# A change to a kernel

A Trainium2 kernel in raw Bass. Each change is traced through the code before it is run; then its result is given, and at the end why.

## The inputs

From the reference program:

~~~python
D_MODEL = 1024
BATCH = 1
SEQ = 256
DEPTH = 1
HEAD_DIM = 64
MIX_WIDTH = D_MODEL
A_WIDTH = MIX_WIDTH // 2
B_WIDTH = MIX_WIDTH - A_WIDTH
A_HEADS = A_WIDTH // HEAD_DIM
B_HEADS = B_WIDTH // (2 * HEAD_DIM)
DIL_PATTERNS = ((128, 1), (512, 4), (2048, 16))
BAND_BLOCK = 128
Q_BLOCK = 128
N_EXPERTS = 32
TOP_K = 4
D_FF = D_MODEL
SWIGLU_LIMIT = 7.0
SWIGLU_ALPHA = 1.702
MOE_BLOCK = 128
RMS_EPS = 1e-6
ATTN_SCALE = HEAD_DIM ** -0.5
IN_SIZES = (A_WIDTH, A_WIDTH, A_WIDTH, B_WIDTH, B_WIDTH, B_WIDTH)
IN_WIDTH = sum(IN_SIZES)
IN_SPLITS = tuple(int(v) for v in np.cumsum(IN_SIZES)[:-1])
DEPTH_2 = 2
GRID_W = 64
CTX_LEN = 256
N_Q_HEADS = 8
N_KV_HEADS = 2
GQA_GROUP = N_Q_HEADS // N_KV_HEADS
HEAD_DIM_2 = 128
ATTN_WIDTH = N_Q_HEADS * HEAD_DIM_2
KV_WIDTH = N_KV_HEADS * HEAD_DIM_2
ROPE_THETA = 10000.0
ROPE_FREQS = HEAD_DIM_2 // 4
ATTN_SCALE_2 = 1.0 / math.sqrt(HEAD_DIM_2)
GMLP_WIDTH = D_MODEL
GMLP_GROUPS = 4
GMLP_GROUP_DIM = GMLP_WIDTH // GMLP_GROUPS
def setup_inputs(seed=0):
    out = dict(first_inputs(seed))
    for name, value in second_inputs(seed + 1).items():
        if name != "x":
            out[name + "_2"] = value
    return out
def setup_inputs(seed=0):
    import zlib
    import numpy as np
    out = dict(_drawn_inputs(seed))
    spreads = {}
    factors = {'norm1_g': 2.817,
     'a_q_norm_g': 8.0,
     'a_k_norm_g': 8.0,
     'b_q_norm_g': 5.135,
     'b_k_norm_g': 4.755,
     'lambda_q1': 8.0,
     'lambda_q2': 2.914,
     'diff_norm_g': 4.555,
     'b_router': 4.59,
     'b_gate_up': 8.0,
     'b_down': 8.0,
     'ctx_2': 3.116,
     'q_norm_g_2': 8.0,
     'k_norm_g_2': 8.0,
     'conv_b_2': 7.909,
     'conv_norm_b_2': 8.0}
    for name, (base, spread) in spreads.items():
        noise = np.random.default_rng([zlib.crc32(name.encode()), seed]).standard_normal(out[name].shape)
        drawn = base * np.exp(spread * noise) if base else spread * noise
        out[name] = jnp.asarray(drawn.astype(out[name].dtype))
    for name, factor in factors.items():
        out[name] = (out[name] * factor).astype(out[name].dtype)
    return out
~~~

## The kernel

This version passes the check below. Parts that the changes do not touch are left out, as marked.

~~~python
from contextlib import ExitStack, contextmanager
import numpy as np
import concourse.bass as bass
from concourse import mybir
F32 = mybir.dt.float32
I32 = mybir.dt.int32
U32 = mybir.dt.uint32
ALU = mybir.AluOpType
ACT = mybir.ActivationFunctionType
AX = mybir.AxisListType.X
P = 128
D = 1024
KD = D // P
SEQ = 256
TT = SEQ // P
# ... lines 16 to 31 left out
MODW = 384
MOD1 = 6 * D // MODW
MODF = MODW // P
EARLY = 6
# ... lines 36 to 84 left out
def _place():
# ... lines 86 to 88 left out
    after = {("cg", 0): [("h", 3)], ("gu", 0): [("turn", 5)], ("qkv", 4): [("turn", 0)], ("qkv", 5): [("turn", 2)],
             ("out", "gmlp", 0): [("sv", 3)], ("out", "attn", 0): [("avg", H2 - 1)], ("out", "conv", 0): [("var",)],
             ("h", 0): [], ("mu",): [("out", "gmlp", 3)], ("var",): [("mu",)], ("bc", 0): [("out", "attn", 3)], ("bc", 1): [("bc", 0)],
             ("wo", 3): [("bc", 1)]}
# ... lines 93 to 102 left out
    place, done, n = {}, {}, 0
# ... lines 104 to 192 left out
    held, before = {}, {}
    for c in range(CH["total"]):
        s = place_of(c)[0]
        before[c] = held.get(s)
# ... lines 197 to 221 left out
CST = {}
def _cst():
    c = 0
    for name, n in (("ident", 128), ("ones", 128), ("tri", 128), ("iota", 2 * CAP), ("iotae", NE), ("index", 1), ("lane", 1), ("fold", 32), ("pairsel", 2), ("cos", 128),
# ... lines 226 to 232 left out
class Signals:
# ... lines 234 to 237 left out
    def sem(self, name):
        if name not in self.sems:
            self.sems[name] = self.ctx.enter_context(self.nc.semaphore(name))
        return self.sems[name]
    def mark(self, name, *keys, inc=1):
        name = self.prefix + name
        self.count[name] = self.count.get(name, 0) + inc
        for key in keys:
            assert (self.prefix, key) not in self.marks, key
            self.marks[self.prefix, key] = (name, self.count[name], self.tag)
        return self.sem(name), inc
    def at(self, key, lag=0):
        found = self.known.get((self.prefix, key)) or self.known.get(("", key))
        if found is None:
            assert not self.known, key
            return self.sem("unknown"), 1
        name, v, tag = found
        step, trips = self.per.get((tag, name), (0, 1))
        if tag is not None and tag == self.tag:
            v -= lag * step
            assert v >= 1, (key, v)
            return self.sem(name), self.i * step + v
        return self.sem(name), v + step * (trips - 1)
    def last(self, name):
        name = self.prefix + name
        if self.tag is None:
            return self.sem(name), self.count[name]
        return self.sem(name), self.i * self.per.get((self.tag, name), (1, 1))[0] + self.count[name]
# ... lines 266 to 278 left out
def build(nc, args, known, per):
    stream, mods_d, mods2_d, cols_d, rows_d, cst_d, x_d, ctx_d, ws_d, wr_d, bd_d, bgu_d, out_d = args
    with ExitStack() as ctx:
        def sb(name, shape, dt=F32):
            return ctx.enter_context(nc.sbuf_tensor(name, shape, dt))
# ... lines 284 to 286 left out
        cst = sb("cst", [P, CST["total"]])
# ... lines 288 to 292 left out
        cond = sb("cond", [P, 24])
# ... lines 294 to 301 left out
        ps = ctx.enter_context(nc.psum_tensor("ps", [P, 8, 512], F32))
# ... lines 303 to 305 left out
        K = Signals(nc, ctx, known, per)
        mark, at, last = K.mark, K.at, K.last
        landed = [K.sem(f"weights_landed{s}") for s in range(RING + 1)]
        inputs_stored = K.sem("input_rows_stored")
        inputs_came = [K.sem(f"input_rows_came{s}") for s in range(2)]
        upper_came = K.sem("upper_input_rows_came")
        gains_stored = K.sem("gain_rows_stored")
        gains_spread = K.sem("gain_rows_spread")
        SPREAD = {(0, 0): 1, (0, 1): 3, (1, 0): 4, (1, 1): 5}
        rows_stored = K.sem("expert_rows_stored")
        rows_came = [K.sem(f"expert_rows_came{s}") for s in range(4)]
        shared_landed = K.sem("shared_modulation_landed")
        spare_landed = [K.sem(f"spare_weights_landed{s}") for s in range(len(SPARE))]
# ... lines 319 to 324 stand in the diff
            ap = area[:, off:off + n]
            if len(shape) == 2:
                ap = ap.rearrange("p (a b) -> p a b", a=shape[0])
            if len(shape) == 3:
                ap = ap.rearrange("p (a b c) -> p a b c", a=shape[0], b=shape[1])
            return ap
        stat_at = {}
        stat_n = [0]
        def stat(key, n=1):
            if isinstance(key, tuple) and key[-1] in ("ms", "rt", "rstd"):
                key = key[:-1] + ("ssq",)
            if key not in stat_at:
                stat_at[key] = stat_n[0]
                stat_n[0] += n
                assert stat_n[0] <= NSTAT, stat_n
            return stats[:, stat_at[key]:stat_at[key] + n]
        def col(name, i=0, n=1):
            return cols[:, COL[name] + i:COL[name] + i + n]
        def con(name, n, off=0):
            return cst[:, CST[name] + off:CST[name] + off + n]
        ident, ones = con("ident", P), con("ones", P)
        B1 = 2048
        xn1 = v(B1, TT, D)
# ... lines 348 to 385 left out
        came = [v(at_, D) for at_ in (25088, 26112, 18880, 19904)]
# ... lines 387 to 398 left out
        selw = v(12800, TT, WIDE)
        extra = v(25088, 4, 512)
        iotaw = v(B1 + 13269, WIDE)
        dgy = v(B1 + 2048, KD, P)
        gate2b = v(B1 + 3072, D)
# ... lines 404 to 409 stand in the diff
            return v(B1 + 14336 if g == EARLY - 1 else MODW * (g % EARLY if g < EARLY else g - EARLY), MODW)
        condb = v(B1 + 4096, KD, 64)
        pairb = [v(B1 + 4608, 512), v(B1 + 7168, 512)] * 2 + [v(29184, 512), v(29696, 512)] * 2
        part2 = v(B1 + 15808, MODC, MODC * P)
        part2t = v(B1 + 16320, 2 * MODC * P)
        folded = rows[:, 0:256].rearrange("p (g r f s) -> p g r f s", g=2, r=4, f=MODG * MODC)
        mods2 = v(25088, KD, MODC * P)
        spare = [v(at_, 4, 512) for at_ in (25088, 27136, 15808, 18880)]
# ... lines 418 to 473 left out
        def tokens_of(l, i, t):
            n = SEQ // 2 if l else SEQ
            at_ = t if l or second(i) else 1 - t
            return slice(n * at_, n * at_ + n)
        def quarter(l, i, t, part):
            if second(i):
                return hid[:, 8 * FF2[i % 4][1] + 4 * part:8 * FF2[i % 4][1] + 4 * part + 4, tokens_of(l, i, t)]
            return hT[:, 4 * part:4 * part + 4, tokens_of(l, i, t)]
# ... lines 482 to 494 left out
        def ends(l, i, t, o):
            if second(i):
                n = 1 if l else TT
                at_ = 512 * FF2[i % 4][0] + 256 * o
                return yb[:, n * t:n * t + n, at_:at_ + 256]
# ... lines 500 to 503 left out
        condv = cond[:, 8:24].rearrange("p (s k) -> p k s", s=2)
        xn1v = v(B1, KD, SEQ)
        spill_landed = [K.sem(f"spill_weights_landed{s}") for s in range(SPILL_RING)]
# ... lines 507 to 523 left out
        def _(pe):
            mm = nc.tensor.matmul
            nxt = {"folds": 0, "acc": 0, "aux": 0, "side": 0, "all": 0}
            banks = {"acc": (0, 1, 2, 3), "aux": (4, 5, 6, 7), "side": (2, 3), "folds": (1,), "all": tuple(range(8))}
            def claim(pool, key):
                if pool == "context":
                    b = 4
                elif pool == "context_second":
                    b = 6
                elif pool == "context_aux":
                    b = 5
                else:
                    b = banks[pool][nxt[pool] % len(banks[pool])]
                    nxt[pool] += 1
                if b in users:
                    pe.wait_ge(*at(("drained", users[b])))
                users[b] = key
                bank_of[key] = b
                return b
            def chunk(c):
                if c > K.asked:
                    pe.wait_ge(*landing_of(c))
                    K.asked = c
# ... lines 547 to 552 left out
            def features(first, kgs, rhs, n, key, j0=0, nb=4, ready=None):
                for j in range(nb):
                    b = claim("acc", (key, j0 + j))
# ... lines 556 to 562 left out
            def tokens(first, kgs, lhs, tiles, key, ready=None, then=None):
                for t in range(tiles):
                    b = claim("acc", (key, t))
                    for k in range(4 * kgs):
                        if ready and t == 0:
                            pe.wait_ge(*at(ready[k]))
                        w = chunk(first + k // 4)
                        i = mm(ps[:, b, :], lhs(k, t), w[:, k % 4, :], start=(k == 0), stop=(k == 4 * kgs - 1))
# ... lines 571 to 576 stand in the diff
                    for j in range(MODF):
                        f = MODF * m + j
                        i = mm(ps[:, b, f:f + 1], part1(g)[:, j * P:(j + 1) * P], ones[:, 0:1], start=True, stop=True)
                i.then_inc(*mark("modulation_full", ("full", key)))
            def turn(src, key, n, ready, first=0):
                b = claim("aux", key)
                for r in ready:
                    pe.wait_ge(*at(r))
# ... lines 585 to 592 stand in the diff
                for t in range(TT):
                    c0 = (0, 512, 1536, 2048)[m]
                    turn(lambda j: proj[:, t, c0 + j * P:c0 + (j + 1) * P], ("qk", m, t), 4, [("qkn", m)])
            for g in range(3):
                tokens(CH["w_in"] + 2 * g, 2, lambda k, t: hT1[:, k, t * P:(t + 1) * P], TT, ("proj", g),
# ... lines 598 to 600 left out
            def later_products():
                for g in range(3, 6):
                    for t in range(TT):
                        key = (("proj", g), t)
                        b = claim("side", key)
# ... lines 606 to 612 left out
            def pair_products():
                for n in range(PAIRG + PAIRL):
                    b = claim("side", ("pair", n))
# ... lines 616 to 629 left out
            def fold_pair(n):
                if n <= PAIRG:
                    b = claim("aux" if n < PAIRG else "folds", ("pairs", n))
# ... lines 633 to 638 left out
                i.then_inc(*mark("modulation_full", ("full", ("pairs", n))))
            def head(key, q, k, hp, lo):
                b = claim("acc", key)
# ... lines 642 to 649 left out
            def weigh(key, vcol, n, between):
                turn(lambda j: sbuf_p[:, key[1] % 2, j * P:(j + 1) * P], ("pt",) + key, 3, [("prob",) + key])
                between()
                b = claim("aux", ("o",) + key)
# ... lines 654 to 660 left out
            banks["acc"] = (0, 1)
# ... lines 662 to 672 left out
            for h in range(B_HEADS + 1):
# ... lines 674 to 678 left out
                if h:
                    weigh(("B", h - 1), 2560 + P * (h - 1), P, lambda: pair_rows(rows_))
                    close_sums(("ada", h), FOLDS[h - 1], claim("aux", ("ada", h)))
# ... lines 682 to 684 left out
            banks["acc"] = (0, 1, 2, 3)
# ... lines 686 to 695 left out
            for k in range(KD):
                turn(lambda t: xn1[:, t, k * P:(k + 1) * P], ("h2", k), TT, ["xn2"])
            b = claim("aux", "logits")
# ... lines 699 to 825 left out
            def expert_chunk(e, ci, wait_it):
# ... lines 827 to 832 left out
                if wait_it:
                    base = 16 * (2 * NE * (K.spill_pass) + ci // SPILL_RING + 1)
                    pe.wait_ge(spill_landed[ci % SPILL_RING], K.i * 32 + base)
# ... lines 836 to 940 left out
            def expert(tag, e, before, scattered, weighed, sums, work):
# ... lines 942 to 973 left out
                if sums and sums_at(e):
# ... lines 975 to 980 left out
                    i.then_inc(*mark("modulation_full", (tag, "sums")))
# ... lines 982 to 996 left out
            def ending(tag, done):
                for t in range(TT):
                    pe.wait_ge(*at((done, "y")))
                    pe.wait_ge(*at((done, "y+", 1) if t == 0 else (("end", tag), "y+", 0)))
# ... lines 1001 to 1037 left out
            for l in range(LAYERS):
# ... lines 1039 to 1124 left out
                def feature_sum(which):
                    b = claim("aux", (L, which))
                    pe.wait_ge(*at((L, "tiles_added", which, KD - 1)))
                    mm(ps[:, b, 0:N], ones, totals_over[which], start=True, stop=True).then_inc(*mark("mixed_full", ("full", (L, which))))
                def later_sums(g, part=None):
                    key = ("sums", g) if part is None else ("sums", g, part)
                    n = MODG * MODC
                    lo, hi = (0, n) if part is None else (n // 2 * part, n // 2 * part + n // 2)
                    b = claim("aux" if part == 0 or g > MODS // MODG else "all", key)
                    pe.wait_ge(*at(("folded_half" if part == 0 else "folded", g)))
# ... lines 1135 to 1137 left out
                    i.then_inc(*mark("modulation_full", ("full", key)))
# ... lines 1139 to 1146 left out
                def parts(c, key, halves, between):
                    bs = [claim("acc", (key, j)) for j in range(4)]
                    for n, (lo, hi) in enumerate(halves):
# ... lines 1150 to 1159 left out
                def mixed(t, g):
                    b = claim("acc", ((L, "wo", g), t))
# ... lines 1162 to 1179 left out
                def product(i, p):
                    n = N if l == 0 else P
                    first, last_ = not second(i) or i % 2 == 0, group(i) == i
                    key = (L, "part", group(i), p)
                    b = claim("all", key) if first else bank_of[key]
# ... lines 1185 to 1231 left out
        def _(dve):
            V = nc.vector
            TS, TT_, STT = V.tensor_scalar, V.tensor_tensor, V.scalar_tensor_tensor
            def B(key):
                return bank_of[key]
            def rstd_of(key, n, width):
# ... lines 1238 to 1253 stand in the diff
                    dve.wait_ge(*last("partial_steps"))
                    STT(acc, w[:, k], cond[:, k:k + 1], acc, ALU.mult, ALU.add).then_inc(*mark("partial_steps", *([("part", g)] if k == KD - 1 else [])))
                    yield
            def whole_sums(g):
                for _ in partial_sums(g):
                    pass
            def take_mod(key, f0, n):
                dve.wait_ge(*at(("full", key)))
                TT_(mod[:, f0:f0 + n], ps[:, B(key), 0:n], col("b_ada", f0, n), ALU.add).then_inc(*mark("vector_steps", ("drained", key)))
                dve.wait_ge(*last("vector_steps"))
# ... lines 1264 to 1273 stand in the diff
            dve.wait_ge(*last("vector_steps"))
            def modulate(name, A, sh):
                for k in range(KD):
                    dve.wait_ge(*at(("full", (name, k))))
# ... lines 1278 to 1304 left out
            def head_norms(m):
                r = rstd_of(("qk", m), 16, HD1)
                for t in range(TT):
                    i = TT_(heads(m, t), heads(m, t), r[:, 8 * t:8 * t + 8].unsqueeze(2).to_broadcast([P, 8, HD1]), ALU.mult)
                i.then_inc(*mark("normed", ("qkn", m)))
# ... lines 1310 to 1325 left out
            for s in range(2):
                V.tensor_copy(condb[:, :, 32 * s:32 * s + 32], cond[:, 8 + 8 * s:16 + 8 * s].unsqueeze(2).to_broadcast([P, KD, 32])).then_inc(*mark("vector_steps", *(["condb"] if s else [])))
# ... lines 1328 to 1349 left out
            for h in range(A_HEADS + 1):
# ... lines 1351 to 1353 left out
                if h < A_HEADS:
# ... lines 1355 to 1361 left out
                    V.reciprocal(stat((("A", h), "rden"), 2), stat((("A", h), "den"), 2)).then_inc(*mark("vector_steps"))
# ... lines 1363 to 1384 left out
                V.tensor_copy(ov, ps[:, B(key), 0:256].rearrange("p (t d) -> p t d", t=TT)).then_inc(*mark("vector_steps", ("drained", key)))
# ... lines 1386 to 1391 left out
            for h in range(B_HEADS + 1):
# ... lines 1393 to 1396 left out
                if h < B_HEADS:
                    for c in range(2):
                        dve.wait_ge(*at(("exp", ("B", h, c))))
                        V.reciprocal(stat(("B", h, c, "rd"), 2), stat((("B", h, c), "den"), 2)).then_inc(*mark("vector_steps"))
# ... lines 1401 to 1426 left out
            i.then_inc(*mark("normed", "oB"))
# ... lines 1428 to 1434 left out
            for t in range(TT):
                for g in range(2):
                    dve.wait_ge(*at(("full", ("mixT", t, g))))
                    xs = x[:, t, 512 * g:512 * g + 512]
                    TT_(xs, xs, ps[:, B(("mixT", t, g)), :], ALU.add).then_inc(*mark("x_updated", ("drained", ("mixT", t, g)), *(["x1"] if t == 1 and g == 1 else [])))
# ... lines 1440 to 1442 left out
            i.then_inc(*mark("normed", "xn2"))
# ... lines 1444 to 1453 left out
                V.tensor_copy(idxf[:, t, :], idx[:, t, :]).then_inc(*mark("vector_steps"))
# ... lines 1455 to 1457 left out
            for t in range(TT):
                dve.wait_ge(*at(("gexp", t)))
                V.reciprocal(stat(("gr", t)), stat(("gsum", t))).then_inc(*mark("vector_steps"))
# ... lines 1461 to 1484 left out
                V.tensor_copy(gate[:, 0:NE, t], gpick[:, t, :]).then_inc(*mark("vector_steps"))
# ... lines 1486 to 1500 left out
                V.tensor_reduce(moved_, temp, AX, ALU.add).then_inc(*mark("vector_steps"))
# ... lines 1502 to 1508 left out
                V.tensor_copy(table[:, LASTB, :], moved_).then_inc(*mark("vector_steps"))
# ... lines 1510 to 1537 left out
                V.tensor_copy(order[:, 0:NE], others).then_inc(*mark("vector_steps"))
# ... lines 1539 to 1554 left out
                V.tensor_copy(iotaw[:, 0:CAP], iot[:, 0:CAP]).then_inc(*mark("vector_steps"))
# ... lines 1556 to 1558 left out
            def normalise(L, norm, t, ready):
# ... lines 1560 to 1562 left out
                TS(dst, src, r, None, ALU.mult).then_inc(*mark("normed", (L, ready, t)))
# ... lines 1564 to 1589 left out
            def modulation_steps(m, w, part2, part2t):
                conds = 2 if m < MODS + MODG else 1
                for k in range(KD):
                    for s in range(conds):
                        c = cond[:, 8 + 8 * s + k:9 + 8 * s + k]
                        acc = part2[:, s]
# ... lines 1596 to 1642 left out
            def context_heavy(step):
                kind, i = step[0], step[-1]
                key = ("C",) + step
                if kind in ("gate", "wo") or step == ("qkv", 1):
                    if step == ("wo", 3):
                        r = rstd_of(("C", "y"), TT, D)
                        dve.wait_ge(*at(("drained", ("C", "bc", 1))))
                        for t in range(TT):
                            STT(yc[:, t, :], yc[:, t, :], r[:, t:t + 1], bcc, ALU.mult, ALU.mult).then_inc(*mark("vector_steps"))
                            dve.wait_ge(*last("vector_steps"))
                            TT_(ctxr[:, t, :], ctxr[:, t, :], yc[:, t, :], ALU.add).then_inc(*mark("x_updated", ("L0", "x1", TT + t)))
# ... lines 1654 to 1665 left out
                if kind in ("gu", "gv"):
# ... lines 1667 to 1675 left out
                    if step == ("gv", 3):
# ... lines 1677 to 1681 left out
                        j.then_inc(*mark("normed", ("C", "gvn")))
                if kind == "qkv":
# ... lines 1684 to 1693 left out
                    TT_(heads_(tqc[:, i % 4]), heads_(tbc), rows[:, g0:g0 + P].unsqueeze(1).to_broadcast([P, 4, P]), ALU.mult).then_inc(*mark("normed", ("drained", key)))
# ... lines 1695 to 1712 left out
            def context_light(step):
# ... lines 1714 to 1732 left out
                if kind == "score":
                    V.tensor_reduce(stat(("C", "nm"), TT), pairs(ps[:, b, :]), AX, ALU.max, negate=True).then_inc(*mark("maxima_ready", ("C", "nm", i)))
                    dve.wait_ge(*at(("drained", key)))
                    V.reciprocal(stat(("C", "rd"), TT), stat(("C", "den"), TT)).then_inc(*mark("vector_steps"))
# ... lines 1737 to 1753 left out
                if kind == "var":
                    TS(rsc, ps[:, b, 0:SEQ], 1.0 / D, EPS, ALU.mult, ALU.add).then_inc(*mark("vector_steps", ("drained", key), ("ms", ("C", "cvn"))))
                    dve.wait_ge(*at(("root", ("C", "cvn"))))
                    V.reciprocal(rsc, rsc).then_inc(*mark("vector_steps"))
# ... lines 1758 to 1782 left out
                V.tensor_reduce(at_slot, at_row, AX, ALU.add).then_inc(*mark("vector_steps"))
# ... lines 1784 to 1911 left out
            V.tensor_reduce(onehot[:, 0:NE], ident.rearrange("p (r e) -> p e r", e=NE), AX, ALU.add).then_inc(*mark("vector_steps"))
# ... lines 1913 to 1952 left out
            V.tensor_copy(stat("done"), flag[:, 0:1]).then_inc(*mark("x_updated", *[("x2", t) for t in range(TT)]))
            def coefficients(l, parts):
                dve.wait_ge(*last("modulation_read"))
                for part in parts:
# ... lines 1957 to 1961 left out
                    for s in range(conds):
                        for scale, gain, at_ in ((8, "mix_pre", 0), (32, "ffn_pre", 2)):
                            if f0 <= scale < f1:
                                STT(aff[:, at_ + s], modb[:, s, scale:scale + 8], 1.0, col((gain, l), 0, 8), ALU.add, ALU.mult).then_inc(*mark("vector_steps"))
                                dve.wait_ge(*last("vector_steps"))
                        for gate_, gain, at_ in ((16, "mix_post", 4), (40, "ffn_post", 6)):
                            if f0 <= gate_ < f1:
                                TT_(aff[:, at_ + s], modb[:, s, gate_:gate_ + 8], col((gain, l), 0, 8), ALU.mult).then_inc(*mark("vector_steps", ("gain", l, at_ // 2 - 2, s)))
# ... lines 1970 to 1979 left out
            for l in range(LAYERS):
# ... lines 1981 to 2059 left out
                i.then_inc(*mark("normed", (L, "gvn")))
# ... lines 2061 to 2090 left out
                def head_norm(g, t):
# ... lines 2092 to 2115 left out
                    if t >= TT:
                        TT_(hv(dst), hv(qn), gb, ALU.mult).then_inc(*mark("normed", ready))
                    else:
# ... lines 2119 to 2129 left out
                        TT_(dst, dst, scr[:, 3, 0:w_], ALU.add).then_inc(*mark("normed", ready))
                    dve.wait_ge(*last("normed"))
# ... lines 2132 to 2141 left out
                for n in range(len(units)):
                    if n < len(units):
# ... lines 2144 to 2149 left out
                        for t in range(TT):
                            dve.wait_ge(*at(("drained", (key, "s", t))))
                            V.reciprocal(stat(("rden", t)), stat(("den", n % 2, t))).then_inc(*mark("vector_steps"))
# ... lines 2153 to 2186 left out
                V.reciprocal(scr[:, 1, 0:N], scr[:, 1, 0:N]).then_inc(*mark("vector_steps"))
                dve.wait_ge(*last("vector_steps"))
                for k in range(KD):
                    TT_(cv[:, k, 0:N], cv[:, k, 0:N], scr[:, 1, 0:N], ALU.mult).then_inc(*mark("vector_steps"))
                    dve.wait_ge(*last("vector_steps"))
                    TS(cv[:, k, 0:N], cv[:, k, 0:N], col(("conv_g", l), k), col(("conv_nb", l), k), ALU.mult, ALU.add).then_inc(*mark("normed", (L, "cvz", k)))
# ... lines 2193 to 2270 left out
                def taken(i, p):
                    dve.wait_ge(*at((L, "made", i, p)))
                    return like(l, i, ps[:, B((L, "part", i, p)), :])
# ... lines 2274 to 2276 left out
                def free(i, p):
                    return "drained", (L, "part", i, p)
                def sum_of(i):
                    return like(l, i, partial[GROUPS.index(i) % 2])
                def onto(i, t, o, part, *keys, op=ALU.add):
                    dst = ends(l, i, t, o)
                    if second(i) and i > 8:
                        plus(dst, dst, part, *keys[:1], op=op)
                        plus(dst, dst, sum_of(i), *keys[1:])
                    else:
                        plus(dst, sum_of(i), part, *keys, op=op)
                def combine_first(i):
                    part = taken(i, 2)
                    dve.wait_ge(*at((L, "first", i)))
                    onto(i, 0, 0, part, free(i, 2), (L, "ended", i, 0, 0))
# ... lines 2292 to 2346 left out
        def _(act):
# ... lines 2348 to 2351 left out
            for dst, src, name in ((cols[:, 0:head], cols_d[:, 0:head], "cols"), (x[:, :, :], x_d, "x"),
                                   (cst[:, 0:tri], cst_d[:, 0:tri], "cst")):
                act.dma_start(dst, src).then_inc(*mark("load_" + name, name, inc=16))
            def sumsq(key, tiles, junk, ready=()):
                for r in ready:
                    act.wait_ge(*at(r))
                for t, src in enumerate(tiles):
# ... lines 2359 to 2361 left out
                root(key, len(tiles))
            def root(key, n):
                act.wait_ge(*at(("ms", key)))
                A(stat((key, "rt"), n), stat((key, "ms"), n), ACT.Sqrt).then_inc(*mark("roots_ready", ("root", key)))
            act.wait_ge(*at("cols"))
# ... lines 2367 to 2372 stand in the diff
                                   (wr[:, :, :], wr_d, "wr"), (bdn[0:NE, :], bd_d, "bdn"), (ws[:, :, :, :], ws_d, "ws")):
                act.dma_start(dst, src).then_inc(*mark("load_" + name, name, inc=16))
            act.wait_ge(*at("ldot"))
            A(stat("lexp", 2), stat("ldot", 2), ACT.Exp).then_inc(*mark("exps_ready", "lexp"))
            def copied(g, t):
                act.wait_ge(*at(("full", (("proj", g), t))))
                A(proj[:, t, 512 * g:512 * g + 512], ps[:, B((("proj", g), t)), :], ACT.Identity).then_inc(*mark("products_copied", ("drained", (("proj", g), t))))
# ... lines 2380 to 2385 left out
            def turned_prob(n):
# ... lines 2387 to 2390 left out
                A(sbuf_pt[:, key[1] % 2], ps[:, B(("pt",) + key), 0:384], ACT.Identity).then_inc(*mark("turned_copied", ("drained", ("pt",) + key)))
# ... lines 2392 to 2405 left out
            for h in range(B_HEADS):
# ... lines 2407 to 2419 left out
                A(pairb[h], ps[:, B(("pair", h)), :], ACT.Identity).then_inc(*mark("products_copied", ("drained", ("pair", h))))
            turned_prob(A_HEADS + B_HEADS - 1)
            root("oB", 8)
            act.wait_ge(*at(("full", ("ada", B_HEADS))))
            act.dma_start(ctxr[:, :, :], ctx_d).then_inc(*mark("load_ctx", "ctx", inc=16))
            sumsq("x2", [x[:, t, :] for t in range(TT)], junk1b, ["x1"])
            def pair_sums(n):
                act.wait_ge(*at(("full", ("pair", n))))
                act.wait_ge(*at(("full", ("pairs", n - 2)) if n > PAIRG + 1 else ("part", MOD1 - 1)))
                A(pairb[n], ps[:, B(("pair", n)), :], ACT.Identity).then_inc(*mark("products_copied", ("drained", ("pair", n))))
# ... lines 2430 to 2433 left out
            act.wait_ge(*at("x1"))
            for n in range(4):
                act.dma_start(bgu[NE * n:NE * n + NE, :], bgu_d[:, 512 * n:512 * n + 512]).then_inc(*mark("load_bgu", *(["bgu"] if n == 3 else []), inc=16))
            for t in range(TT):
                for g in range(2):
                    act.wait_ge(*at(("full", ("h2t", t, g))))
                    A(xn1[:, t, 512 * g:512 * g + 512], ps[:, B(("h2t", t, g)), :], ACT.Identity).then_inc(*mark("turned_copied", ("drained", ("h2t", t, g))))
                    act.wait_ge(*last("turned_copied"))
                    act.dma_start(rows_h[SEQ * g + P * t:SEQ * g + P * t + P, :], xn1[:, t, 512 * g:512 * g + 512]).then_inc(inputs_stored, 16)
            for n in range(PAIRG + 1, PAIRG + PAIRL):
                pair_sums(n)
            def totals_begin(t):
                for g in range(2):
                    act.wait_ge(*at(("full", ("bias", t, g))))
                    A(yacc[:, t, 512 * g:512 * g + 512], ps[:, B(("bias", t, g)), :], ACT.Identity).then_inc(*mark("products_copied", ("drained", ("bias", t, g))))
# ... lines 2449 to 2454 left out
            def context_heavy(step):
# ... lines 2456 to 2466 left out
                if kind in ("gu", "gv"):
                    A(tbc, ps[:, b, :], ACT.Square).then_inc(*mark("squares_ready", ("sq", key)))
                    act.wait_ge(*at(("cub", key)))
                    A(tbc, tbc, ACT.Sigmoid, scale=GELU_C).then_inc(*mark("sigmoids", ("gs", key)))
# ... lines 2471 to 2479 left out
                if step == ("qkv", 1):
                    A(vb[:, TT:2 * TT, :], pairs(ps[:, b, :]), ACT.Identity).then_inc(*mark("values_ready", ("drained", key)))
# ... lines 2482 to 2486 left out
                if kind == "wo":
                    A(yc[:, :, SEQ * i:SEQ * i + SEQ], pairs(ps[:, b, :]), ACT.Identity).then_inc(*mark("products_copied", ("drained", key)))
# ... lines 2489 to 2491 left out
            def context_light(step):
# ... lines 2493 to 2519 left out
                if kind == "turn":
                    dst = kT[:, :, SEQ:2 * SEQ] if i == 0 else qTc[:, 2 * (i - 2):2 * (i - 2) + 2, :]
                    A(dst, pairs(ps[:, b, :]), ACT.Identity).then_inc(*mark("turned_copied", ("drained", key)))
                if kind == "prob":
                    A(ptc, pairs(ps[:, b, :]), ACT.Identity).then_inc(*mark("turned_copied", ("drained", key)))
                if kind == "avg":
                    A(qTc[:, i, :], ps[:, b, 0:SEQ], ACT.Identity).then_inc(*mark("heads_read", ("drained", key)))
                if kind == "bc":
                    A(bcc[:, 512 * i:512 * i + 512], ps[:, b, :], ACT.Identity).then_inc(*mark("spread_copied", ("drained", key)))
# ... lines 2529 to 2540 left out
            def rows_in(tag, n=0):
                if n < 2:
                    act.wait_ge(*at((tag, "rows")))
                    A(xes[n], ps[:, 2, :], ACT.Identity).then_inc(*mark("rows_copied", (tag, "xe")))
# ... lines 2545 to 2550 left out
                A(xT, ps[:, 3, :].rearrange("p (c q) -> p c q", c=4), ACT.Identity).then_inc(*mark("inputs_ready", (tag, "xT")))
            def wide_block(tag, work):
                for h in range(2):
                    act.wait_ge(*at((tag, "g", h)))
                    A(sgw[h], gbw[h], ACT.Sigmoid, scale=ALPHA).then_inc(*mark("sigmoids", (tag, "sig", h)))
# ... lines 2556 to 2562 left out
                A(selgT, ps[:, 2, 0:SEQ], ACT.Identity).then_inc(*mark("selection_ready", (tag, "selgT")))
# ... lines 2564 to 2571 left out
            def expert(tag, weighed, store, work):
                act.wait_ge(*at((tag, "g")))
                A(sg, gb, ACT.Sigmoid, scale=ALPHA).then_inc(*mark("sigmoids", (tag, "sig")))
# ... lines 2575 to 2577 left out
                if weighed:
                    act.wait_ge(*at((tag, "selT")))
                    A(selgT, ps[:, 2, 0:SEQ], ACT.Identity).then_inc(*mark("selection_ready", (tag, "selgT")))
                act.wait_ge(*at((tag, "aTr")))
                A(actT, ps[:, 0, :].rearrange("p (c q) -> p c q", c=4), ACT.Identity).then_inc(*mark("hidden_copied", (tag, "actT")))
# ... lines 2583 to 2587 left out
                A(ysb, ps[:, 7 if store else 1, :], ACT.Identity).then_inc(*mark("outputs_ready", (tag, "y")))
# ... lines 2589 to 2601 left out
            with nc.scalar.If(over > 0):
                K.prefix = "spill_"
                for p in range(1, NPASS):
                    tag = f"moe{p}"
                    A(stat(("primer", tag)), stat(("x1", "rt"), TT)[:, 0:1], ACT.Identity).then_inc(*mark("outputs_ready"))
# ... lines 2607 to 2610 left out
            for l in range(LAYERS):
# ... lines 2612 to 2618 left out
                if l == 0:
# ... lines 2620 to 2624 left out
                    act.wait_ge(*at(("L0", "x1", 2 * TT - 1)))
# ... lines 2626 to 2638 left out
                for n in range(len(items) + 1):
# ... lines 2640 to 2644 left out
                    if n:
                        key, dst, w_ = items[n - 1]
                        act.wait_ge(*at(("cub", key)))
                        A(tmp[:, (n - 1) % 4, 0:w_], tmp[:, (n - 1) % 4, 0:w_], ACT.Sigmoid, scale=GELU_C).then_inc(*mark("sigmoids", ("gs", key)))
# ... lines 2649 to 2662 left out
                for g in range(3):
                    for t in range(nh if g == 2 else nt):
# ... lines 2665 to 2668 left out
                        if g == 2:
                            A(vb[:, t, :], ps[:, B(key), 256:512], ACT.Identity).then_inc(*mark("values_ready", ("vcopied", key)))
                        root(key, 4 if g < 2 else 2)
                    for t in range(nt if g else 0):
                        act.wait_ge(*at(("full", (L, "q", g - 1, t))))
                        A(uT[:, 4 * g - 4:4 * g, t * P:(t + 1) * P],
                               ps[:, B((L, "q", g - 1, t)), :].rearrange("p (h q) -> p h q", h=4), ACT.Identity).then_inc(*mark("turned_copied", ("drained", (L, "q", g - 1, t))))
                units = units_of[l]
                for n in range(len(units) + 2):
# ... lines 2678 to 2687 left out
                    if 1 <= n <= len(units):
# ... lines 2689 to 2691 left out
                        for t in range(TT):
# ... lines 2693 to 2695 left out
                            A(ptb[(n - 1) % 2][:, 0:nk, t * P:(t + 1) * P],
                                   ps[:, B((key, "pt", t)), 0:nk * P].rearrange("p (j q) -> p j q", j=nk), ACT.Identity).then_inc(*mark("turned_copied", ("drained", (key, "pt", t))))
                    if n >= 2:
# ... lines 2699 to 2701 left out
                        A(uT[:, h, seg * SEQ:(seg + 1) * SEQ], ps[:, B((key, "o")), 0:SEQ], ACT.Identity).then_inc(*mark("heads_read", ("drained", (key, "o"))))
# ... lines 2703 to 2716 left out
                for t in range(nt):
                    for g in range(2):
                        key = ((L, "wo", g), t)
                        act.wait_ge(*at(("full", key)))
                        A(yb[:, t, 512 * g:512 * g + 512], ps[:, B(key), :], ACT.Identity).then_inc(*mark("products_copied", ("drained", key)))
# ... lines 2722 to 2735 left out
                for n, i in enumerate(GROUPS):
# ... lines 2737 to 2739 left out
                    A(like(l, i, partial[n % 2]), like(l, i, ps[:, B((L, "part", i, 1)), :]), ACT.Identity).then_inc(
                        *mark("products_copied", ("drained", (L, "part", i, 1)), (L, "first", i)))
# ... lines 2742 to 2745 left out
                for part in range(2):
                    tiles = range(nf // 2 * part, nf // 2 * part + nf // 2)
                    for o in range(2):
                        act.wait_ge(*at((L, "ended", FFU - 1, part, o)))
# ... lines 2750 to 2759 left out
        def _(pool):
            pool.wait_ge(*at("x1"))
            pool.wait_ge(*at(("part", MOD1 - 1)))
            for n, (e, ci) in enumerate(SPARE):
# ... lines 2764 to 2785 left out
            for l in range(LAYERS):
# ... lines 2787 to 2839 left out
                for t in range(TT):
                    pool.wait_ge(*at((L, "x1", t)))
                spread_gains(1)
        @block.sync
        def _(sp):
            used = K.sem("weights_used")
            def load(c, slot_, sem):
                sp.dma_start(ring[:, slot_], stream[c].rearrange("p (k n) -> p k n", k=4)).then_inc(sem, 16)
            def one(c, d):
                if c == EXTRA_FIRST:
                    sp.wait_ge(*at((("moe", 0), "chunk", 8)))
                if EARLIER[c] is not None:
# ... lines 2852 to 2859 stand in the diff
                load_mod(g)
            for c in range(CH["moe"]):
                one(c, c)
                for g in {6: (6, 7), 7: (8,), 8: (9, 10), 9: (11,), 10: (12,), 11: (13,), 12: (14,), 13: (15,)}.get(c, ()):
                    load_mod(g)
            sp.wait_ge(*at(("part", MOD1 - 1)))
# ... lines 2866 to 2869 left out
            for e in range(NBLK):
                if e == 1:
                    sp.wait_ge(*at("flag"))
# ... lines 2873 to 2884 left out
            with nc.sync.If(over > 0):
                sp.wait_ge(used, CH["after_moe"])
                again = K.sem("spill_weights_used")
                for ci in range(CPE):
                    if ci >= SPILL_RING:
                        sp.wait_ge(again, ci - SPILL_RING + 1)
                    load(DRAM["moe"] + ci, ci % SPILL_RING, spill_landed[ci % SPILL_RING])
                for p in range(NPASS - 1):
                    with sp.Fori(0 if p else 1, NE) as e:
                        for ci in range(CPE):
                            sp.wait_ge(again, e * CPE + (CPE * NE * p + ci - SPILL_RING + 1))
                            load(e * CPE + (DRAM["moe"] + ci), ci % SPILL_RING, spill_landed[ci % SPILL_RING])
                sp.wait_ge(again, CPE * NE * (NPASS - 1))
# ... lines 2898 to 2903 left out
            with sp.Fori(nxt_c // RING, full_) as r:
                for s in range(RING):
                    sp.wait_ge(used, r * RING + (s - RING + 1))
# ... lines 2907 to 2909 left out
            for name in ("ws", "wr", "bdn", "bgu", "ctx"):
                sp.wait_ge(*at(name))
            for t in range(TT):
                sp.wait_ge(*at(("L1", "x2", t)))
                sp.dma_start(out_d[:, t, :], x[:, t, :]).then_inc(*mark("stored", ("out", t), inc=16))
            sp.wait_ge(K.sem("stored"), 16 * TT)
    return K
def _constants():
# ... lines 2918 to 2920 left out
    c[:, CST["ones"]:CST["ones"] + P] = 1
# ... lines 2922 to 2940 left out
        at = P * t
# ... lines 2942 to 2948 left out
def kernel(**inputs):
# ... lines 2950 to 2955 left out
        at = DRAM[name]
# ... lines 2957 to 2959 left out
    mods = wide(a["w_ada"][0], MODW)
# ... lines 2961 to 2966 left out
        at = DRAM["moe"] + CPE * e
# ... lines 2968 to 2989 left out
    for step in HEAVY:
        kind, i = step[0], step[-1]
        if kind == "cg":
            part = np.concatenate([w[:, 3584 + P * i:3584 + P * i + P], w[:, 4608 + P * i:4608 + P * i + P]], 1)
        elif kind == "out":
            part = out_of[step[1]][1][:, SEQ * i:SEQ * i + SEQ]
        elif kind == "wo":
            part = a["w_out_2"][0][:, SEQ * i:SEQ * i + SEQ]
        else:
            off = {"gu": 1536 + SEQ * i, "gv": 2560 + SEQ * i, "qkv": (1024, 1280, 0, 256, 512, 768)[i % 6],
                   "gate": 5632 + out_of.get(step[1], (0,))[0] + SEQ * i}[kind]
            part = w[:, off:off + SEQ]
# ... lines 3002 to 3037 left out
    def program(known, per):
        nc = bacc.Bacc("TRN2", target_bir_lowering=False, num_devices=1, dynamic_dma_scratch_size=SCRATCH)
        args = [nc.dram_tensor(n, w.shape, F32, kind="ExternalInput").ap() for n, w in arrays.items()]
        args.append(nc.dram_tensor("out", (P, TT, D), F32, kind="ExternalOutput").ap())
# ... lines 3042 to 3046 left out
~~~

## The check

Each version is built for the chip and then run in the instruction-level simulator with its race detector on. The run must end, and the outputs must be finite and agree with the reference within bounds. A version can fail by a data race, a semaphore race, a deadlock, NaN or inf, wrong values, a read of memory that it has not written, or a refusal by the build. The simulator fills memory that was never written with NaN and refuses most reads of bytes that still belong to an earlier tile.

## Change 1, to the kernel above

~~~diff
--- before.py
+++ after.py
@@ -319,6 +319,7 @@
         later_landed = [K.sem(f"later_modulation_landed{s}") for s in range(2)]
         middle_landed = [K.sem(f"middle_modulation_landed{s}") for s in range(2)]
         mods_landed = [K.sem(f"modulation_weights_landed{s}") for s in range(2)]
+        early_landed = [K.sem(f"early_modulation_weights_landed{g}") for g in range(EARLY)]
         def v(off, *shape):
             n = int(np.prod(shape))
             assert off + n <= AREA, (off, n)
@@ -404,6 +405,9 @@
         wr = v(23808, KD, NE)
         bdn = v(24064, D)
         mods = v(25088, 2, KD * MODW)
+        early = [v(at_, KD, MODW) for at_ in (25088, 28160, 6144, 9216, 12288, 18432)]
+        def by_vector(g):
+            return MODF if g >= EARLY or g == EARLY - 2 else MODF - 1
         def sums_at(e):
             return [m // MODG for m, at_ in enumerate(MOD_AT) if at_ is not None and at_ in ((e - 1, 1), (e, 0)) and m % MODG == MODG - 1]
         def part1(g):
@@ -571,6 +575,24 @@
                         closed(i, (key, t), first + k // 4, t == tiles - 1 and k % 4 == 3, k == 4 * kgs - 1)
                     if then:
                         then(t)
+            def early_columns(b):
+                pe.wait_ge(*at("cond"))
+                for m, g in enumerate([*range(EARLY - 2), EARLY - 1, EARLY - 2]):
+                    if by_vector(g) < MODF:
+                        pe.wait_ge(early_landed[g], 16)
+                        for j in range(by_vector(g), MODF):
+                            f = MODF * g + j
+                            for k in range(KD):
+                                i = mm(ps[:, b, f:f + 1], early[g][:, k, j * P:(j + 1) * P], cond[:, k:k + 1], start=(k == 0), stop=(k == KD - 1))
+                    if g == 1:
+                        pe.wait_ge(*at("cst"))
+                    done = [g - 1] if 0 < g < EARLY - 2 else [EARLY - 3] if g == EARLY - 1 else [EARLY - 2, EARLY - 1] if g == EARLY - 2 else []
+                    for d in done:
+                        pe.wait_ge(*at(("part", d)))
+                        for j in range(by_vector(d)):
+                            f = MODF * d + j
+                            i = mm(ps[:, b, f:f + 1], part1(d)[:, j * P:(j + 1) * P], ones[:, 0:1], start=True, stop=True)
+                i.then_inc(*mark("modulation_full", ("full", "ada")))
             def close_sums(key, chunks, b):
                 for m, g in enumerate(chunks):
                     pe.wait_ge(*at(("part", g)))
@@ -585,8 +607,7 @@
                 for j in range(first, n):
                     i = nc.tensor.transpose(ps[:, b, j * P:(j + 1) * P], src(j), ident)
                 i.then_inc(*mark("turned", ("full", key)))
-            pe.wait_ge(*at("cst"))
-            close_sums("ada", range(EARLY), claim("aux", "ada"))
+            early_columns(claim("aux", "ada"))
             for k in range(KD):
                 turn(lambda t: xn1[:, t, k * P:(k + 1) * P], ("h1", k), TT, ["xn1"])
             def turned_heads(m):
@@ -1238,16 +1259,20 @@
                 dve.wait_ge(*at(("ssq", key)))
                 TS(stat((key, "ms"), n), stat((key, "ssq"), n), 1.0 / width, EPS, ALU.mult, ALU.add).then_inc(*mark("means_ready", ("ms", key)))
                 dve.wait_ge(*at(("root", key)))
-                V.reciprocal(stat((key, "rstd"), n), stat((key, "rt"), n)).then_inc(*mark("vector_steps"))
+                V.reciprocal(stat((key, "rstd"), n), stat((key, "rt"), n)).then_inc(*mark("vector_steps", *(["x1_rstd"] if key == "x1" else [])))
                 dve.wait_ge(*last("vector_steps"))
                 return stat((key, "rstd"), n)
             dve.wait_ge(*at("cols"))
             dve.wait_ge(*at("cond_sig"))
             TT_(cond[:, :], cond[:, :], col("cond", 0, 24), ALU.mult).then_inc(*mark("cond_ready", "cond"))
             def partial_sums(g):
-                dve.wait_ge(mods_landed[g % 2], 16 * (g // 2 + 1))
-                w = mods[:, g % 2].rearrange("p (k n) -> p k n", k=KD)
-                acc = part1(g)
+                if g < EARLY:
+                    dve.wait_ge(early_landed[g], 16)
+                    w = early[g][:, :, 0:by_vector(g) * P]
+                else:
+                    dve.wait_ge(mods_landed[g % 2], 16 * ((g - EARLY) // 2 + 1))
+                    w = mods[:, g % 2].rearrange("p (k n) -> p k n", k=KD)
+                acc = part1(g)[:, 0:by_vector(g) * P]
                 TS(acc, w[:, 0], cond[:, 0:1], None, ALU.mult).then_inc(*mark("partial_steps"))
                 yield
                 for k in range(1, KD):
@@ -1264,10 +1289,7 @@
             dve.wait_ge(*last("cond_ready"))
             for g in range(EARLY):
                 if g == 2:
-                    r = rstd_of("x1", TT, D)
-                    for t in range(TT):
-                        i = TS(xn1[:, t, :], x[:, t, :], r[:, t:t + 1], None, ALU.mult)
-                    i.then_inc(*mark("normed", "xn1"))
+                    rstd_of("x1", TT, D)
                 whole_sums(g)
             take_mod("ada", 0, EARLY * MODF)
             STT(aff[:, 0], mod[:, 8:16], 1.0, col("norm1", 0, 8), ALU.add, ALU.mult).then_inc(*mark("vector_steps"))
@@ -2367,6 +2389,10 @@
             A(cond[:, :], col("cond", 0, 24), ACT.Sigmoid).then_inc(*mark("sigmoids", "cond_sig"))
             act.wait_ge(*at("x"))
             sumsq("x1", [x[:, t, :] for t in range(TT)], junk1b)
+            act.wait_ge(*at("x1_rstd"))
+            for t in range(TT):
+                i = A(xn1[:, t, :], x[:, t, :], ACT.Identity, scale=stat(("x1", "rstd"), TT)[:, t:t + 1])
+            i.then_inc(*mark("normed", "xn1"))
             act.wait_ge(*at(("part", EARLY - 1)))
             for dst, src, name in ((rows[:, :], rows_d.partition_broadcast(P), "rows"),
                                    (cst[:, tri:], cst_d[:, tri:], "tables"), (cols[:, head:], cols_d[:, head:], "more_cols"),
@@ -2852,8 +2878,10 @@
                     sp.wait_ge(used, EARLIER[c] + 1)
                 sp.dma_start(kept_at(c), stream[d].rearrange("p (k n) -> p k n", k=4)).then_inc(landing_of(c)[0], 16)
             def load_mod(g):
-                if g >= 2:
-                    sp.wait_ge(*at(("part", g - 2)))
+                if g < EARLY:
+                    sp.dma_start(early[g], mods_d[g].rearrange("p (k n) -> p k n", k=KD)).then_inc(early_landed[g], 16)
+                    return
+                sp.wait_ge(*at(("full", "ada") if g < EARLY + 2 else ("part", g - 2)))
                 sp.dma_start(mods[:, g % 2], mods_d[g]).then_inc(mods_landed[g % 2], 16)
             end, cut = CH["total"], CH["after_moe"]
             for g in range(EARLY):
~~~

### Trace

1. The diff, hunk by hunk.
 - New semaphores `early_landed[0..5]`.
 - `early[0..5]`, each KD*MODW = 3072 words, at 25088, 28160, 6144, 9216, 12288, 18432; `by_vector(g)` is 3 for g=4 and g>=6, else 2.
 - PE gets `early_columns(b)`, which reads `early`, `cond`, `part1` and `ones`, writes the "ada" bank and marks `("full", "ada")`.
 - The `cst` wait and `close_sums("ada", ...)` give way to `early_columns`.
 - `rstd_of` marks `x1_rstd` on `vector_steps` when the key is "x1".
 - `partial_sums` takes `early` for g<6 and `mods` after that, with a new wait count.
 - DVE no longer writes `xn1` or marks `"normed", "xn1"`.
 - ACT writes `xn1` and marks `"normed", "xn1"`.
 - SP `load_mod` fills `early` unguarded, and later groups wait on `("full", "ada")` or a part.

2. Space. `early[0]` is 25088..28160 and `early[1]` 28160..31232, exactly the two `mods` slots. `early[2..4]` cover 6144..15360 without overlap, and `early[5]` covers 18432..21504. `part1(5)` is at 2048+14336 = 16384..16768 and `part1(0..4)` are 0..1920. `xn1` is 2048..4096. None of these meet. The placement of `hT1`, `proj` and `junk1b` is left out.

3. Does a later load overwrite early weights under a PE read? `load_mod(6)` writes slot 0 (`early[0]`) and `load_mod(7)` writes slot 1, both after `at(("full", "ada"))`. That mark sits on the last matmul of `early_columns`. The Trainium skill (TensorE: Matmul & The Clock Gate) states that matmuls complete in program order, so every PE read of `early` is over. DVE's reads ended before `part` 5, which PE waited for. Closed.

4. Landing counts after the split: `mods_landed[g % 2]` now counts only from g=6. For g=6 the wait is 16*(0//2+1) = 16, for g=7 it is 16*(1//2+1) = 16, for g=8 it is 32, and for g=15 it is 16*(9//2+1) = 80, the fifth load in slot 1 (7, 9, 11, 13, 15). The counts agree. Each early load has its own semaphore, so 16 means landed.

5. The PE order is g = 0, 1, 2, 3, 5, 4. The `done` lists are [], [0], [1], [2], [3], [4, 5]. Every part is summed once. `ones` is first read at g=1, after `pe.wait_ge(*at("cst"))`; g=0 uses only `early[0]` and `cond`. `cond` is guarded by `at("cond")`.

6. Columns: for g=0, DVE sums j=0,1 and PE makes f=2 over eight k. For g=5, f=17 comes from PE. For g=4, all of 12..14 come from DVE's sum. All 18 columns are covered. Do the repeated `start` flags damage finished columns? The Trainium skill (PSUM page) says `first_mm` clears bits and not data, and each eight-step group runs uninterrupted, so no open group loses its bits. Closed.

7. The moved `xn1` write: ACT reads `stat(("x1", "rstd"), TT)`, which `stat` maps to `("x1", "ssq")`, the slot DVE's reciprocal writes. `act.wait_ge(*at("x1_rstd"))` orders it. A per-partition `scale` pointer is legal for ACTIVATE.

8. Which value does the new mark receive? `mark` does `self.count[name] = self.count.get(name, 0) + inc` and stores `(name, self.count[name], self.tag)`. The name is only prefix plus "normed"; no engine enters it. The count therefore follows the order in which the bodies are traced: tensor `def _(pe)`, then `def _(dve)`, then `def _(act)`.

9. Before the change, `"normed", "xn1"` was DVE's first such mark, value 1, with `qkn` following from 2. Now the DVE body is traced first and marks `normed` for `qkn` 0..3, `oB`, `xn2`, `(L, ready, t)`, `("C", "gvn")`, `(L, "gvn")`, the head norms and `(L, "cvz", k)` for every layer. If their total is M, ACT's mark, coming after them, records M+1. With `qkn` and `cvz` alone M is at least 12.

10. Could `at` turn M+1 back into a small value? It returns `v + step * (trips - 1)`. An untagged mark has the default (0, 1), giving v. `self.known` only replays the recorded number. Nothing printed renumbers it; lines 266 to 278 are left out.

11. Follow PE. After `early_columns`, `turn(..., ("h1", k), TT, ["xn1"])` waits for `normed >= M+1`. At run time ACT contributes 1. The rest must come from DVE. DVE completes its early sums, `take_mod("ada", ...)` and the affine coefficients, then enters `modulate`, where `dve.wait_ge(*at(("full", (name, k))))` needs the h1 transposes. Those are behind PE's wait. `normed` stays at 1.

12. Can another engine break the cycle? Every other printed `normed` mark belongs to DVE's in-order stream, past `modulate`. ACT passes `part` 5, issues its loads, then waits for `("full", (("proj", g), t))`, which is also PE work after the h1 turns. SP stalls once used chunks stop being reported. Nothing increments `normed` again.

13. A side effect of the shared name: `qkn` 0 now has value 1, which ACT's increment alone can meet, so a wait on it could be satisfied early. That `qkn` wait stands in PE's stream behind the stuck h1 turn, and DVE's `last("normed")` waits stand behind `modulate`. Neither is reached.

14. Weighing: regions, landings, columns and the scale operand hold on the printed lines. The semaphore ambiguity in step 13 is real but lies behind a wait no schedule can satisfy. The forecast is a hang: PE on `normed` at M+1, DVE on the first h1 transpose, ACT on the first projection.

Verdict before the run: it deadlocks (chance of passing: 5 in 100).

### Result

The version deadlocked.

~~~text
DeadlockException: Deadlock detected!
simulate(): machine quiescent with 41 timeline(s) still parked — deadlock:
  core 0 I-10151: parked on SemWait { wait: SyncWait { sync_type: semaphore, id: 147, ant_name: Some("turned"), wait_mode: sem_ge_imm, wait_value: Some(1), wait_reg: None }, receive_overhead_ns: 7 }
  core 0 I-119: parked on SemWait { wait: SyncWait { sync_type: semaphore, id: 146, ant_name: Some("normed"), wait_mode: sem_ge_imm, wait_value: Some(63), wait_reg: None }, receive_overhead_ns: 29 }
[cut]
~~~

## Trying a fix

Steps 9 to 12 found it. `normed` at 63 is the value for `"xn1"`, so M is 62; the park on `turned` at 1 is the `modulate` wait for the first transpose. The message is cut. ACT's mark needs a semaphore of its own, which also removes step 13's ambiguity.

~~~diff
--- before.py
+++ after.py
@@ -2393,5 +2393,5 @@
             for t in range(TT):
                 i = A(xn1[:, t, :], x[:, t, :], ACT.Identity, scale=stat(("x1", "rstd"), TT)[:, t:t + 1])
-            i.then_inc(*mark("normed", "xn1"))
+            i.then_inc(*mark("x1_scaled", "xn1"))
             act.wait_ge(*at(("part", EARLY - 1)))
             for dst, src, name in ((rows[:, :], rows_d.partition_broadcast(P), "rows"),
~~~

ACT's mark becomes value 1 of `x1_scaled`, which its last scaling write can supply, so the h1 turns start. `normed` returns to DVE alone, and `qkn` begins at 1 with a matching increment. The patch needs one more semaphore on top of the six of `early_landed`. The larger risk is an overlap of `early` with left-out regions such as `proj`, which the early hang could have hidden. The printed regions and orders hold, so a pass is likely. Chance of passing: 87 in 100.

The patched version passed the check.

The run confirms that the h1 turns start and that the renamed mark clears the hang; the patched version was not run on a chip. The patch cures the fault and keeps the whole change, at the price of one more semaphore. That `normed` belongs to DVE alone and that `qkn` begins at 1 holds on the printed lines only; left-out lines could add marks. The pass reported no fault in the left-out placements either.

## Why change 1 failed

The rule comes from `mark`, which stores `self.count[name]` as the bodies are traced and takes no account of the engine. Before the change DVE made this mark first in its own order, so tracing order and run order agreed. By the code, a chip would hang as well, since the waits are plain semaphore thresholds; not run.

The trace in hindsight. The forecast was right. Steps 8 to 11 decided it. Steps 8, 10 and 11 hold; steps 9 and 12 are incomplete. Step 9's list leaves out the printed `normed` mark of the context `qkv` steps, which also counts towards M. Step 12 passes over `act.wait_ge(*at("ldot"))`, which stands in ACT's stream before the projection wait; the line that marks `ldot` is not printed, so where ACT parks is not settled. Step 10 left lines 266 to 278 open, and the printed 63 shows that nothing turns the value back into a small one. Step 13's ambiguity is no second fault in PE's `qkn` wait: PE would come to it only after its wait for `normed` at 63, which needs all 62 other increments as well as ACT's. The patched version does not have the ambiguity, since ACT no longer increments `normed` on the printed lines. Step 13 took `qkn` 0 as value 1 although part of the DVE body before it is left out. The unseen placement of `hT1`, `proj` and `junk1b` in step 2 raised no report in the run of the patched version.

To carry over. When a marked write moves to another engine in a kernel whose semaphore values are counted in trace order, check which other engine increments that semaphore name and recompute the value that the moved key receives.
